# A change to a kernel

A Trainium2 kernel in raw Bass. Each change is traced through the code before it is run; then its result is given, and at the end why.

## The inputs

From the reference program:

~~~python
D_MODEL = 1024
BATCH = 1
SEQ = 256
DEPTH = 2
CHUNK = 64
Q_BLOCK = 128
PLE_DIM = 256
D_FF = 2816
CONV_DIM = 512
CONV_GROUPS = 8
CONV_K = 3
N_HEADS = 8
NOPE_DIM = 128
ROPE_DIM = 64
V_DIM = 128
Q_LORA = 384
KV_LORA = 256
ROPE_THETA = 10000.0
EPS = 1e-6
QK_DIM = NOPE_DIM + ROPE_DIM
ATTN_SCALE = QK_DIM ** -0.5
IN_SPLITS = (CONV_DIM, CONV_DIM, CONV_DIM, Q_LORA, KV_LORA, ROPE_DIM, D_MODEL, D_MODEL)
IN_COLS = sum(IN_SPLITS)
GLA_HEADS = 4
GLA_DK = D_MODEL // 2 // GLA_HEADS
GLA_DV = D_MODEL // GLA_HEADS
GLA_GATE_RANK = 16
GLA_TAU = 16.0
GLA_CHUNK = 64
NSA_HEADS = 16
NSA_GROUPS = 4
NSA_HPG = NSA_HEADS // NSA_GROUPS
NSA_HEAD_DIM = D_MODEL // NSA_HEADS
CMP_BLOCK = 32
CMP_STRIDE = 16
CMP_HIDDEN = 256
SLC_BLOCK = 64
SLC_TOP_N = 16
WINDOW = 512
ROPE_THETA_2 = 500000.0
ROT_DIM = NSA_HEAD_DIM // 4
N_EXPERTS = 16
N_EXPERT_GROUPS = 4
EXPERTS_PER_GROUP = N_EXPERTS // N_EXPERT_GROUPS
TOP_K = 2
D_FF_EXPERT = D_MODEL // 4
DN_ALPHA = (2 * DEPTH) ** 0.25
def setup_inputs(seed=0):
    out = dict(first_inputs(seed))
    for name, value in second_inputs(seed + 1).items():
        if name != "x":
            out[name + "_2"] = value
    return out
def setup_inputs(seed=0):
    import zlib
    import numpy as np
    out = dict(_drawn_inputs(seed))
    spreads = {}
    factors = {'nsa_cmp_pe_2': 2.721}
    for name, (base, spread) in spreads.items():
        noise = np.random.default_rng([zlib.crc32(name.encode()), seed]).standard_normal(out[name].shape)
        drawn = base * np.exp(spread * noise) if base else spread * noise
        out[name] = __import__('jax').numpy.asarray(drawn.astype(out[name].dtype))
    for name, factor in factors.items():
        out[name] = (out[name] * factor).astype(out[name].dtype)
    return out
~~~

## The kernel

This version passes the check below. Parts that the changes do not touch are left out, as marked.

~~~python
import math
from contextlib import ExitStack, contextmanager
import numpy as np
import concourse.bass as bass
from concourse import mybir
F32 = mybir.dt.float32
F32R = mybir.dt.float32r
BF16 = mybir.dt.bfloat16
I32 = mybir.dt.int32
ALU = mybir.AluOpType
ACT = mybir.ActivationFunctionType
AX = mybir.AxisListType
P = 128
T = 256
TT = T // P
D = 1024
KD = D // P
# ... lines 18 to 26 left out
LOW = 32
# ... lines 28 to 39 left out
SIDE = 256
FF_TRIPS = DFF // SIDE
HB = DFF // P
# ... lines 43 to 46 left out
QUADS = 3
ROWS_OF_QUADS = QUADS * P
# ... lines 49 to 53 left out
UNIT_HALVES = (slice(0, UNIT // 2), slice(UNIT // 2, UNIT))
PI = math.pi
TURN_PARTS = (6.25, 0.03125, 0.0019350051879882812, 2 * PI - 6.25 - 0.03125 - 0.0019350051879882812)
# ... lines 57 to 63 stand in the diff
              earlier=128, more=EG * EG * SPARE, places=2 * EG, spare=SPARE * (EG - 1))
MASK_COLS = 2 * 3 * P
# ... lines 66 to 69 left out
def offsets(widths):
    at, out = 0, {}
    for name, n in widths.items():
        out[name] = (at, n)
        at += n
    return out, at
# ... lines 76 to 84 left out
def constants():
    c = np.zeros((P, CONST_COLS), np.float32)
    def put(name, a):
        o, n = CONST_AT[name]
        c[:, o:o + n] = np.asarray(a, np.float32).reshape(a.shape[0], n)
# ... lines 90 to 115 left out
    seen = end[None, None, :] <= pos[:, :, None]
# ... lines 117 to 124 left out
    more = np.where(g[None, :, None] < g[:, None, None], SLOT * np.arange(1, SPARE + 1)[None, None], 4.0 * T)
    put("more", np.broadcast_to(more.reshape(1, -1), (P, EG * EG * SPARE)))
    put("places", np.broadcast_to(np.concatenate([SLOT * g, SLOT * (EG - 1 - g)])[None], (P, 2 * EG)))
    put("spare", np.broadcast_to(np.repeat(np.arange(SPARE), EG - 1)[None], (P, SPARE * (EG - 1))))
    return c
def rows(w):
    return w.reshape(w.shape[0] // P, P, w.shape[1]).transpose(1, 0, 2)
def unit(w):
    w = rows(w)
    u = np.zeros((P, UNIT), np.float32)
    u[:, :w.shape[1] * w.shape[2]] = w.reshape(P, -1)
    return u
def halves(w):
    return [unit(w[:, c:c + SIDE]) for c in range(0, w.shape[1], SIDE)]
def feed_forward_units(gate, up, down):
    out = []
    for i in range(gate.shape[1] // SIDE):
        s = slice(i * SIDE, (i + 1) * SIDE)
# ... lines 143 to 148 stand in the diff
        def ffn(n):
            gu = a[f"ffn{n}_w_gu"][l]
# ... lines 151 to 153 left out
        b, c, v, q, kv, kr, gc, gm = np.split(w, np.cumsum([CONV, CONV, CONV, QL, KVL, ROPE, D]), axis=1)
        half = ROPE // 2
        units += [unit(q[:, :SIDE]), unit(q[:, SIDE:]), unit(kv),
                  unit(np.concatenate([np.tile(kr[:, :half], (1, 2)), np.tile(kr[:, half:], (1, 2))], 1))]
        units += halves(c) + halves(v) + halves(b) + halves(gc) + halves(gm)
# ... lines 159 to 162 left out
        units += [unit(np.concatenate([r1, r2], 1)), unit(nope[:, :512]), unit(nope[:, 512:])]
        ukv = a["w_ukv"][l].reshape(KVL, NH, NOPE + VD)
        units += [unit(ukv[:, :, :NOPE].reshape(KVL, -1)), unit(ukv[:, :, NOPE:].reshape(KVL, -1))]
        units += [unit(a["w_conv_out"][l][:, :512]), unit(a["w_conv_out"][l][:, 512:])]
        units += halves(a["w_mla_out"][l]) + halves(a["w_o"][l])
        units += ffn(2)
        units += [unit(a["w_ple_proj"][l][:, :512]), unit(a["w_ple_proj"][l][:, 512:])]
        units += halves(a["w_ple_gate"][l])
    w = a["gla_w_in_2"][0]
# ... lines 172 to 178 stand in the diff
    q = q.reshape(D, NHEADS, DH)[:, NSA_HEADS].reshape(D, NHEADS * DH)
    units += [unit(kc), unit(vc)] + halves(q)
    for name in ("nsa_w_cmp_k1_2", "nsa_w_cmp_v1_2"):
        w1 = a[name][0]
        units += [unit(w1[:D]), unit(w1[D:])]
    units += [unit(ks), unit(kw)]
# ... lines 185 to 191 stand in the diff
        return np.concatenate([rows(weights_of(g)).reshape(P, -1) for g in range(EG)], 1)
    sets = []
# ... lines 194 to 199 left out
        for half in range(2):
# ... lines 201 to 203 left out
def small_operands(a):
    s = np.zeros((P, SMALL_COLS), np.float32)
    def put(name, v):
        o, n = SMALL_AT[name]
        s[:v.shape[0], o:o + n] = v.reshape(v.shape[0], n)
# ... lines 209 to 226 left out
    for part in range(0, P, LOW):
# ... lines 228 to 239 left out
class Seen:
    def __init__(self, who, per_trip):
        self.who, self.per_trip, self.count, self.loops = who, per_trip, {}, []
    def more(self, sem, n=1, tag=""):
        key = sem.name + tag
        self.count[key] = self.count.get(key, 0) + n
        return self.at(sem, tag)
    def at(self, sem, tag=""):
        key = sem.name + tag
        value = self.count.get(key, 0)
        for label, trip in self.loops:
            step = self.per_trip.get((self.who, label, key), 0)
            if step:
                value = trip * step + value
        return value
    @contextmanager
    def loop(self, engine, label, trips):
        before = dict(self.count)
# ... lines 258 to 265 left out
def two_blocks(nc, per_trip, stream, expert_sets, consts, masks, smalls, x_in, p_in, pos_in, out):
    n_units = stream.shape[0]
    with ExitStack() as ctx:
        def sb(name, shape, dt=F32):
# ... lines 270 to 277 left out
        x32 = sb("x32", [P, KD, T])
# ... lines 279 to 295 left out
        y_hi, y_lo = y_both[:, 0], y_both[:, 1]
# ... lines 297 to 304 left out
        def psa_of(bank):
            return psa[:, bank, :]
# ... lines 307 to 388 left out
        x_flat = [t[:].rearrange("p k t -> p (k t)") for t in (x_hi, x_lo)]
        one_hot = x_flat[0][:, 0:TT * ROWS_OF_QUADS].rearrange("p (a s) -> p a s", a=TT)
        one_hot_f = one_hot.bitcast(F32)
        one_hot_t = x_flat[1][:, 0:QUADS * T].rearrange("p (q t) -> p q t", q=QUADS)
        slots_x = view(0, KD, ROWS_OF_QUADS)
# ... lines 394 to 401 stand in the diff
        run_banks = [[psd_of(0), psa_of(0), psa_of(1)], [psd_of(1), psd_of(2), psd_of(3)]]
        turn_banks = [psa_of(2)[:, 0:T], psa_of(3)[:, 0:T], psa_of(2)[:, T:2 * T], psa_of(3)[:, T:2 * T]]
        scatter_banks = [psd_of(0), psa_of(0), psa_of(1), psa_of(2)]
        n_tok = x32[:].rearrange("p k t -> p (k t)").rearrange("p (a d) -> p a d", a=TT)
# ... lines 406 to 410 left out
        turn_rest = [psd_of(1), psd_of(2), psd_of(3), psa_of(3)]
# ... lines 412 to 492 left out
        first_normal, second_normal = sem("first_normal"), sem("second_normal")
        turned = sem("turned")
        even_normed, odd_normed = sem("even_normed"), sem("odd_normed")
        token_hi = sem("token_hi")
        tile_out = sem("tile_out")
        logits_out, token_lo = sem("logits_out"), sem("token_lo")
# ... lines 499 to 514 left out
        block = ctx.enter_context(nc.Block())
        def pair(bank):
# ... lines 517 to 526 stand in the diff
            return n_tok[:, tt, 512 * half:512 * half + 512].rearrange("p (a t) -> p a t", a=2)
        def hidden_banks(trip):
# ... lines 529 to 531 left out
        def four(half, acc=psa):
            return acc[:, 2 * half:2 * half + 2, :].rearrange("p a (b t) -> p (a b) t", b=2)
        @block.sync
        def _(sp):
# ... lines 536 to 540 left out
            def fetch(at):
                s = ring[0] % SLOTS
                ring[0] += 1
                for c, landed in zip(UNIT_HALVES, (raw_full[s], raw_rest[s])):
                    sp.wait_ge(lo_done, seen.more(lo_done))
                    sp.dma_start(raw[:, s, c], stream[at, :, c]).then_inc(landed, 16)
            def experts(units_before, layer):
                for n in range(SETS):
# ... lines 549 to 553 left out
                    elif n >= PLACES:
                        sp.wait_ge(set_done, layer * SETS + n - PLACES + 1)
                    sp.dma_start(moe_w[:, EG * place:EG * place + EG, :].rearrange("p g c -> p (g c)"),
                                 expert_sets[layer * SETS + n]).then_inc(set_in[place], 16)
# ... lines 558 to 575 left out
        def _(pool):
# ... lines 577 to 585 left out
            def number_slots():
# ... lines 587 to 595 left out
                        j += n
                ins.then_inc(ids_ready, 1)
# ... lines 598 to 612 stand in the diff
            ins.then_inc(pads_zeroed, 1)
            pool.wait_ge(queries_copied, 1)
# ... lines 615 to 623 left out
            for t in range(2 * NHEADS):
                pool.wait_ge(share_ready, t + 1)
# ... lines 626 to 632 stand in the diff
            seen.more(unit_done, SLOTS, "result")
            ring = [0]
# ... lines 635 to 637 left out
            def split_hi():
# ... lines 639 to 642 left out
                act.activation(w_hi[:, s, UNIT_HALVES[0]], raw[:, s, UNIT_HALVES[0]], ACT.Copy).then_inc(hi_done, 1)
                act.wait_ge(raw_rest[s], seen.more(raw_rest[s], 16))
                act.activation(w_hi[:, s, UNIT_HALVES[1]], raw[:, s, UNIT_HALVES[1]], ACT.Copy).then_inc(hi_done, 1)
            def split_x(pieces, src, hi, to=0):
                for a, b in pieces:
                    act.wait_ge(x32_ready, seen.more(x32_ready))
                    act.activation(hi[:, to + a:to + b, :], src[:, a:b, :], ACT.Copy).then_inc(xh_ready, 1)
            def operand_piece(j, gains, hi):
                act.wait_ge(norm_in, seen.more(norm_in))
                for k in (2 * j, 2 * j + 1):
                    ins = act.activation(hi[:, k, :], h[:, k, :], ACT.Copy, scale=gains[:, k:k + 1])
# ... lines 654 to 666 left out
            def half_squares(half):
                k = slice(4 * half, 4 * half + 4)
# ... lines 669 to 671 left out
            def inverse_root(mean_square, features=D, eps=EPS):
# ... lines 673 to 676 left out
            def token_norm(i, z, banks, split=False):
# ... lines 678 to 680 left out
                act.activation(tok_rstd, tok_rstd, ACT.Exp, scale=-0.5).then_inc(tok_rstd_ready, 1)
                act.wait_ge(shift_ready, seen.more(shift_ready))
# ... lines 683 to 690 stand in the diff
                        c = i * KD + k
# ... lines 692 to 697 left out
                def high(j):
                    lo, hi = PIECES[j]
                    act.activation(x_hi[:, lo:hi, :], h[:, lo:hi, :], ACT.Copy).then_inc(xh_ready, 1)
# ... lines 701 to 704 left out
                for j in (0, 2):
                    act.wait_ge(even_normed, seen.more(even_normed))
# ... lines 707 to 712 stand in the diff
                step(act.activation(rs, tok_mv[:, tt, 1:2], ACT.Ln, bias=LN_EPS / ALPHA ** 2))
                act.activation(rs, rs, ACT.Exp, scale=-0.5).then_inc(tok_rstd_ready, 1)
                act.wait_ge(shift_ready, seen.more(shift_ready))
# ... lines 716 to 721 stand in the diff
                        c, t0 = i * KD + k, (k % 2) * T + tt * P
                        ins = act.activation(h[:, k, tt * P:tt * P + P], banks[pair_of][:, t0:t0 + P], ACT.Identity,
# ... lines 724 to 738 left out
            def feed_forward(gains, to, ahead=False):
                split_hi()
                inverse_root(psa[:, 3, 0:T])
                act.preload_act_table(ACT.Silu)
                for i in range(FF_TRIPS):
                    acc = hidden_banks(i)
                    act.wait_ge(unit_done, seen.more(unit_done, tag="result"))
                    act.activation(act_gate[:], acc[:, 0:2, T:2 * T], ACT.Copy).then_inc(low_copied, 1)
# ... lines 747 to 750 left out
                    act.activation(side[:, 0, :], acc[:, 2, T:2 * T], ACT.Copy).then_inc(low_copied, 1)
                    act.wait_ge(unit_done, seen.more(unit_done, tag="result"))
                    act.activation(side[:, 1, :], acc[:, 3, T:2 * T], ACT.Copy).then_inc(low_copied, 1)
                    split_hi()
                    act.wait_ge(side_ready, seen.more(side_ready))
                    act.activation(hid_both[:, 2 * i:2 * i + 2, 0, :], side[:], ACT.Copy).then_inc(hid_hi, 1)
                for u in range(FF_TRIPS):
# ... lines 758 to 760 left out
                    for b in LAST_IN_UNIT[u]:
                        if b % 2 == 1:
                            operand_piece(b // 2, gains, to)
# ... lines 764 to 773 stand in the diff
                        act.wait_ge(quad_out, seen.more(quad_out))
# ... lines 775 to 778 left out
                    act.activation(moe_gate[:, q, :], run_banks[e % 2][q][:, 0:SIDE], ACT.Silu).then_inc(moe_silu, 1)
                def hidden_copied(i):
                    act.wait_ge(moe_turned, seen.more(moe_turned))
                    act.activation(hid[:, i // QUADS, i % QUADS, :], turn_banks[i % 4], ACT.Copy).then_inc(moe_hid_copied, 1)
                def out_hi(half):
                    for q in range(QUADS):
# ... lines 785 to 788 left out
                        act.activation(y_h[:, q, 512 * half:512 * half + 512], run_banks[half][q],
                                       ACT.Copy).then_inc(moe_out_hi, 1)
                def copied(n):
# ... lines 792 to 794 left out
                    for i in range(2):
                        act.activation(copies[n % 2][:, 2 * i, :],
                                       moe_w[:, bass.ds(groups[i] + EG * (n % PLACES), 1), :].rearrange("p a c -> p (a c)"),
                                       ACT.Copy).then_inc(act_copied, 1)
# ... lines 799 to 805 stand in the diff
                    c = (2 if last else 0) * KD + k
                    act.activation(slots_x[:, k, :], gather_banks[k][:, 0:ROWS_OF_QUADS], ACT.Identity,
# ... lines 808 to 814 left out
                act.activation(one_hot_t[:, 0:2, :], psa[:, 3, :].rearrange("p (q t) -> p q t", q=2), ACT.Copy)
                act.activation(one_hot_t[:, 2, :], psd[:, 3, 0:T], ACT.Copy).then_inc(one_hot_copied, 1)
# ... lines 817 to 834 left out
            def attention(items, probs, probs_t):
                act.preload_act_table(ACT.Exp)
                for t in range(items + 4):
                    if 0 <= t - 2 < items:
                        act.wait_ge(t_done, seen.more(t_done))
                        act.activation(probs_t[t % 2], psd[:, t % 2, 0:384], ACT.Copy).then_inc(pt_ready, 1)
# ... lines 841 to 848 left out
                    if 0 <= t - 4:
                        i = t - 4
                        act.wait_ge(pv_done, seen.more(pv_done))
                        act.activation(y_hi[:, i, :], psd[:, 2 + i % 2, 0:T], ACT.Copy).then_inc(xh_ready, 1)
# ... lines 853 to 856 left out
            for l in range(DEPTH):
# ... lines 858 to 878 left out
                act.activation(g_conv, g_conv, ACT.Sigmoid).then_inc(act_out, 1)
# ... lines 880 to 882 left out
                act.activation(g_mla, g_mla, ACT.Sigmoid).then_inc(act_out, 1)
                units(1)
                units(2, lambda j: act.activation(q_n[:, 4 * j:4 * j + 4, :], four(j), ACT.Copy).then_inc(act_evac, 1))
                units(1, lambda j: act.activation(keys_n, psd[:].rearrange("p a (b t) -> p (a b) t", b=2),
                                                  ACT.Copy).then_inc(act_evac, 1))
# ... lines 888 to 893 left out
                act.activation(x_hi[:, 6:8, :], p_all[:, bass.ds(l * 2, 2), :], ACT.Copy).then_inc(act_out, 1)
                feed_forward(gain("ple"), y_hi, ahead=True)
                units(2, lambda j: act.activation(g_mla[:, 4 * j:4 * j + 4, :], four(j), ACT.Copy).then_inc(gate_out, 1),
# ... lines 897 to 900 left out
                for j in range(4):
# ... lines 902 to 905 left out
                    act.activation(gj, gj, ACT.Sigmoid).then_inc(gate_out, 1)
# ... lines 907 to 954 left out
            for a in range(2):
# ... lines 956 to 960 left out
                act.activation(by_block(y_hi, a)[:, :, 60:62], pe_both, ACT.Copy).then_inc(xh_ready, 1)
            units(2)
            act.wait_ge(pe_to_act, seen.more(pe_to_act))
            act.activation(nsa_gates, psd[:, 0, 0:96].rearrange("p (a c) -> p a c", a=2),
                           ACT.Sigmoid).then_inc(mix_known, 1)
# ... lines 966 to 990 left out
            act.activation(nsa_pt, four(1, psd), ACT.Copy).then_inc(pt_copied, 1)
            for t in range(0, items + 6, 2):
# ... lines 993 to 998 left out
                if t >= 8 and t % 4 == 0:
                    i = (t - 8) // 4
                    act.wait_ge(o_summed, seen.more(o_summed))
                    act.activation(y_hi[:, i, :], psd[:, 2 + i % 2, 0:T], ACT.Copy).then_inc(xh_ready, 1)
                if 0 <= t - 2 < items:
                    act.wait_ge(t_done, seen.more(t_done))
                    act.activation(nsa_probs_t[:, (t - 2) % 4], psd[:, 0, 0:384], ACT.Copy).then_inc(pt_ready, 1)
# ... lines 1006 to 1011 left out
        def _(dve):
# ... lines 1013 to 1022 left out
            def split_lo():
                s = ring[0] % SLOTS
                ring[0] += 1
                for c in UNIT_HALVES:
                    dve.wait_ge(hi_done, seen.more(hi_done))
                    dve.tensor_tensor(w_lo[:, s, c], raw[:, s, c], w_hi[:, s, c], ALU.subtract).then_inc(lo_done, 1)
            def split_lo_half(half):
                s, c = ring[0] % SLOTS, UNIT_HALVES[half]
                dve.wait_ge(hi_done, seen.more(hi_done))
                dve.tensor_tensor(w_lo[:, s, c], raw[:, s, c], w_hi[:, s, c], ALU.subtract).then_inc(lo_done, 1)
                ring[0] += half
            def split_x(pieces, src, hi, lo, to=0):
                for a, b in pieces:
                    dve.wait_ge(xh_ready, seen.more(xh_ready))
                    dve.tensor_tensor(lo[:, to + a:to + b, :], src[:, a:b, :], hi[:, to + a:to + b, :],
                                      ALU.subtract).then_inc(x_ready, 1)
# ... lines 1039 to 1056 left out
            def token_norm(i, z, banks, chunks, split=False):
# ... lines 1058 to 1064 left out
                for tt in range(TT):
                    dve.tensor_scalar(normal(tt, 0), z(tt, 0), tok_mv[:, tt, 0:1], tok_rstd[:, tt:tt + 1],
                                      ALU.subtract, ALU.mult).then_inc(first_normal, 1)
# ... lines 1068 to 1099 left out
            def feed_forward(gains, to, ahead=False):
# ... lines 1101 to 1103 left out
                for i in range(FF_TRIPS):
# ... lines 1105 to 1120 left out
                    dve.tensor_tensor(hid_both[:, k, 1, :], side[:], hid_both[:, k, 0, :], ALU.subtract).then_inc(hid_ready, 1)
                def output(b):
                    if b < KD - 1:
                        dve.wait_ge(bank_done, seen.more(bank_done))
                    else:
                        dve.wait_ge(unit_done, seen.at(unit_done, "result"))
# ... lines 1127 to 1151 left out
            def attention(items, scale, probs):
                for t in range(items + 5):
                    if 0 <= t - 5:
                        i = t - 5
                        dve.wait_ge(xh_ready, seen.more(xh_ready))
                        dve.tensor_tensor(y_lo[:, i, :], psd[:, 2 + i % 2, 0:T], y_hi[:, i, :],
                                          ALU.subtract).then_inc(o_done, 1)
# ... lines 1159 to 1185 left out
            for l in range(DEPTH):
# ... lines 1187 to 1305 left out
                dve.tensor_tensor(x_lo[:, 6:8, :], p_all[:, bass.ds(l * 2, 2), :], x_hi[:, 6:8, :],
                                  ALU.subtract).then_inc(x_ready, 1)
# ... lines 1308 to 1370 left out
            dve.tensor_tensor(gla_t.rearrange(by_chunk, c=CHUNK),
                              b_c[:, :, CHUNK - 1:CHUNK].broadcast_to([P, n_c, CHUNK]), b_c,
                              ALU.subtract).then_inc(for_act, 1)
# ... lines 1374 to 1438 left out
            split_x(PIECES[0:2], x32, y_hi, y_lo)
            two_heads_normed(1)
            split_x(PIECES[2:4], x32, y_hi, y_lo)
            def tile_norm(tt, z):
# ... lines 1443 to 1447 left out
                                         ALU.mult).then_inc(shift_ready, 1)
# ... lines 1449 to 1454 stand in the diff
                    dve.wait_ge(turned, seen.more(turned))
# ... lines 1456 to 1461 left out
            def projection_norm(i):
# ... lines 1463 to 1465 left out
                for half in range(2):
                    dve.wait_ge(tile_out, seen.more(tile_out))
                    moments_of([(0, psa_of(half))], half)
# ... lines 1469 to 1474 stand in the diff
                tile_norm(1, projected)
# ... lines 1476 to 1478 left out
            def compared(score, n_x):
                def at(t, mine):
                    v = t[:, 0:n_x * EG].rearrange("p (x e) -> p x e", e=EG)
                    v = v.unsqueeze(3) if mine else v.unsqueeze(2)
                    return v.broadcast_to([P, n_x, EG, EG])
                full = slice(0, n_x * EG * EG)
# ... lines 1485 to 1487 left out
                return at(score, False), at(score, True), gt, ge, gt3, ge3, lower
# ... lines 1489 to 1501 left out
                step(dve.tensor_reduce(r_win, unbeaten, AX.X, ALU.min))
# ... lines 1503 to 1516 stand in the diff
                    if i >= QUADS:
                        dve.wait_ge(moe_turned, seen.more(moe_turned))
                    dve.scalar_tensor_tensor(moe_side[:, q, :], moe_gate[:, q, :], slot_gates[:, q, e:e + 1],
                                             run_banks[e % 2][q][:, SIDE:2 * SIDE], ALU.mult, ALU.mult).then_inc(moe_hid, 1)
# ... lines 1521 to 1528 left out
                def out_lo(half):
                    c = slice(512 * half, 512 * half + 512)
                    for q in range(QUADS):
                        dve.wait_ge(moe_out_hi, seen.more(moe_out_hi))
                        dve.tensor_tensor(y_l[:, q, c], run_banks[half][q], y_h[:, q, c].bitcast(F32),
                                          ALU.subtract).then_inc(moe_out_lo, 1)
# ... lines 1535 to 1550 left out
                near, far = (const("places").rearrange("p (n g) -> p n g", n=2)[:, i].unsqueeze(1).broadcast_to([P, TT, EG])
# ... lines 1552 to 1569 left out
                                      ALU.is_equal).then_inc(slots_known, 1)
                step(dve.tensor_tensor(r_upto_tile, const("spare").rearrange("p (d g) -> p d g", g=EG - 1),
# ... lines 1572 to 1578 stand in the diff
                    c = (2 if last else 0) * KD + k
                    dve.tensor_scalar(slots_x[:, k, :], gather_banks[k][:, 0:ROWS_OF_QUADS], small("ln_g")[:, c:c + 1],
# ... lines 1581 to 1597 left out
                dve.tensor_tensor(own_parts[:, :, 1], r_own, own_parts[:, :, 0].bitcast(F32),
                                  ALU.subtract).then_inc(gates_ready, 1)
# ... lines 1600 to 1632 left out
            def block_low(a):
# ... lines 1634 to 1638 left out
                dve.tensor_tensor(by_block(y_lo, a)[:, :, 60:62], pe_both, by_block(y_hi, a)[:, :, 60:62],
                                  ALU.subtract).then_inc(x_ready, 1)
# ... lines 1641 to 1664 left out
            by_head = "p (a h) -> p a h"
# ... lines 1666 to 1717 left out
            dve.tensor_tensor(rows_s, rows_s, top.unsqueeze(2).broadcast_to([P, nrow, 16]),
                              ALU.subtract).then_inc(for_act, 1)
# ... lines 1720 to 1740 left out
            def nsa_scale(t):
                i, branch, side_of = t // 4, t % 4 // 2, t % 2
# ... lines 1743 to 1745 left out
                part = nsa_probs[:, t % 4, 0:P]
                dve.tensor_scalar(part, part, nsa_share[:, t % 4, 0:1], gate, ALU.mult, ALU.mult).then_inc(share_ready, 1)
            for t in range(0, items + 6, 2):
# ... lines 1749 to 1762 left out
                if t >= 8 and t % 4 == 0:
                    i = (t - 8) // 4
                    dve.wait_ge(xh_ready, seen.more(xh_ready))
                    dve.tensor_tensor(y_lo[:, i, :], psd[:, 2 + i % 2, 0:T], y_hi[:, i, :],
                                      ALU.subtract).then_inc(o_done, 1)
# ... lines 1768 to 1772 left out
        def _(pe):
# ... lines 1774 to 1786 left out
            def product(out, w, x, first, last, weights_move=False):
                (wh, wl), (xh, xl) = w, x
                for n, (a, b) in enumerate(((wh, xh), (wh, xl), (wl, xh))):
                    lhs, rhs = (b, a) if weights_move else (a, b)
                    ins = pe.matmul(out, lhs, rhs, start=first and n == 0, stop=last and n == 2,
                                    skip_group_check=True)
                return ins
            def parts(s, a, b):
                return w_hi[:, s, a:b], w_lo[:, s, a:b]
            def by_pieces(s, outs, x, ready):
                for piece in PIECES:
                    pe.wait_ge(ready, seen.more(ready))
# ... lines 1799 to 1804 left out
            def columns(outs, nk, x, k0=0, first_wait=(), ready=x_ready):
                s = take()
                n = len(outs)
                if first_wait == STARTS:
                    by_pieces(s, outs, x, ready)
                    return
                for j, out in enumerate(outs):
                    for k in range(nk):
                        if j == 0 and k in first_wait:
                            pe.wait_ge(ready, seen.more(ready))
# ... lines 1815 to 1820 left out
            x, y = (x_hi, x_lo, x_both), (y_hi, y_lo, y_both)
            def dense(n, nk, blocks, operand, signal=evac, first_wait=(), k0=0, bank=0,
                      acc=psa, ready=x_ready):
                banks = max(1, blocks // 2)
                for j in range(n):
                    settle(4 // banks - 1)
                    b0 = 2 * ((bank + j * banks) % 4)
                    columns([block_of(b0 + i, acc) for i in range(blocks)], nk, operand, k0,
                            first_wait if j == 0 else (), ready)
# ... lines 1830 to 1838 left out
            def keep_warm(n, bank):
                for _ in range(n):
                    pe.matmul(bank, zero[:, 0:P], zero[:], start=True, stop=True, skip_group_check=True)
            def residual(out, tt, ks, first=False):
                for n, k in enumerate(ks):
                    pe.matmul(out[:, n * P:n * P + P], h[:, k, tt * P:tt * P + P], ident,
                              start=first and n == 0, stop=False, is_transpose=True, skip_group_check=True)
            def projected_residual(bank):
                tt, half = bank // 2, bank % 2
# ... lines 1848 to 1857 stand in the diff
                for piece in range(4):
                    half, ready = piece % 2, (first_normal, second_normal)[piece % 2]
                    pe.wait_ge(ready, seen.more(ready))
                    k0 = 4 * half + 2 * (piece // 2)
                    for k in (k0, k0 + 1):
                        c = (k % 2) * T + tt * P
                        ins = pe.transpose(banks[k // 2][:, c:c + P], n_tok[:, tt, k * P:k * P + P], ident)
                        if k % 2 == 1:
                            ins.then_inc(turned, 1)
            def logits(tt):
                w = small("w_router").rearrange("p (k e) -> p k e", k=KD)
                for j, pair_of in enumerate((0, 2, 1, 3)):
                    ready = (even_normed, odd_normed)[j % 2]
                    pe.wait_ge(ready, seen.more(ready))
# ... lines 1872 to 1875 left out
            def out_projection(first_wait=(), ready=x_ready, late_residual=False):
                s = take()
                projected_tile(s, 0, 0, first_wait, ready)
                projected_tile(s, 0, 1).then_inc(unit_done, 1)
# ... lines 1880 to 1886 stand in the diff
                    projected_residual(3)
                for j in range(1, 4):
                    if j == 3:
                        turn_tile(0, turn_psd)
                    projected_tile(places[j - 1], j, 1).then_inc(unit_done, 1)
                logits(0)
                keep_warm(3, turn_psd[3])
                turn_tile(1, turn_psd)
                logits(1).then_inc(logits_out, 1)
            def token_norm(banks):
                keep_warm(12, banks[3])
                for half, ready in enumerate((first_normal, second_normal)):
                    for tt in range(TT):
                        pe.wait_ge(ready, seen.more(ready))
                        for k in range(4 * half, 4 * half + 4):
                            c = (k % 2) * T + tt * P
                            ins = pe.transpose(banks[k // 2][:, c:c + P], n_tok[:, tt, k * P:k * P + P], ident)
                            if tt == 1 and k % 2 == 1:
                                ins.then_inc(turned, 1)
            def feed_forward(operand=x):
                def gate_up(acc, part, waits=()):
                    def high(j, ks):
                        for k in ks:
                            pe.matmul(acc[:, 2 * part + j, :], parts(s, (2 * k + j) * P, (2 * k + j + 1) * P)[0],
                                      operand[2][:, :, k, :], start=k == 0, stop=False, skip_group_check=True)
                    def low(j, ks):
                        for k in ks:
                            ins = pe.matmul(acc[:, 2 * part + j, 0:T], parts(s, (2 * k + j) * P, (2 * k + j + 1) * P)[1],
# ... lines 1915 to 1939 left out
                hid_before = seen.at(hid_ready)
                for u in range(FF_TRIPS):
                    s = take()
                    first, after = PER_UNIT * u, PER_UNIT * u + PER_UNIT
                    for b in range(first // HB, (after - 1) // HB + 1):
                        out = output_bank(b)
                        here = range(max(first, b * HB), min(after, b * HB + HB))
                        for place in here:
                            k, at = place - b * HB, place - first
# ... lines 1949 to 1953 left out
                            pe.matmul(out, parts(s, at * P, at * P + P)[0], hid_both[:, k], start=k == 0, stop=False,
                                      skip_group_check=True)
                        for place in here:
                            k, at = place - b * HB, place - first
                            ins = pe.matmul(out[:, 0:T], parts(s, at * P, at * P + P)[1], hid_both[:, k, 0, :],
# ... lines 1959 to 1964 left out
                seen.more(hid_ready, FF_TRIPS)
# ... lines 1966 to 1972 stand in the diff
                pe.matmul(psa[:, 1, 0:n], tri, r_won, start=True, stop=False, skip_group_check=True)
                pe.matmul(psa[:, 1, EG:n], every, r_won[:, 0:EG], start=False, stop=False, skip_group_check=True)
                for tt in range(TT):
# ... lines 1976 to 1986 stand in the diff
                            ins.then_inc(gathered, 1)
                for half in range(2):
# ... lines 1989 to 1997 stand in the diff
                                       for d in range(QUADS)]
# ... lines 1999 to 2004 left out
                def weights_of(n, q, j, k):
                    place, c = n % PLACES, slice(512 * k, 512 * k + 512)
# ... lines 2007 to 2023 left out
                def gate_up(e, m, behind=None):
# ... lines 2025 to 2028 left out
                    for q in range(QUADS):
                        if e == 0 and m == 0 and q == 2:
                            pe.wait_ge(slots_act, seen.at(slots_act) + 1)
# ... lines 2032 to 2072 left out
                pe.wait_ge(slots_act, seen.at(slots_act) + K_SETS - 1)
                pe.wait_ge(slots_dve, seen.at(slots_dve) + K_SETS - 1)
# ... lines 2075 to 2151 left out
            for l in range(DEPTH):
                feed_forward()
                for j, n in enumerate((2, 1, 2, 1)):
                    dense(1, KD, n, x, first_wait=STARTS if j == 0 else (), bank=j)
# ... lines 2156 to 2182 left out
                dense(1, 4, 4, x, first_wait=(0,), acc=psd)
# ... lines 2184 to 2202 left out
                dense(2, KD, 2, y, signal=None, first_wait=(KD - 2, KD - 1), ready=o_done)
                settle()
                dense(2, KD, 2, y, signal=None, bank=2)
                dense(4, KD, 2, x, signal=None, first_wait=STARTS)
# ... lines 2207 to 2209 left out
                pe.wait_ge(norm_in, seen.at(norm_in) - 2)
                dense(2, 2, 4, x, signal=gate_out, k0=6)
                settle(1)
                for j in range(4):
                    if j == 2:
                        settle()
                    dense(1, KD, 2, y, signal=None, first_wait=STARTS if j == 0 else (), bank=j)
# ... lines 2217 to 2221 left out
            dense(1, KD, 2, x, first_wait=STARTS)
# ... lines 2223 to 2226 left out
            for k in range(KD):
                part = slice(LOW * (k % 4), LOW * (k % 4) + LOW)
# ... lines 2229 to 2317 left out
            def mixing_gates(j):
                ready = (even_normed, odd_normed)[j % 2]
                pe.wait_ge(ready, seen.more(ready))
# ... lines 2321 to 2514 left out
~~~

## The check

Each version is built for the chip and then run in the instruction-level simulator with its race detector on. The run must end, and the outputs must be finite and agree with the reference within bounds. A version can fail by a data race, a semaphore race, a deadlock, NaN or inf, wrong values, a read of memory that it has not written, or a refusal by the build. The simulator fills memory that was never written with NaN and refuses most reads of bytes that still belong to an earlier tile.

## Change 1, to the kernel above

~~~diff
--- before.py
+++ after.py
@@ -57,7 +57,6 @@
 HALVES = [(0, 4), (4, 8)]
 PIECES = [(0, 2), (2, 4), (4, 6), (6, 8)]
 STARTS = (0, 2, 4, 6)
-TOKEN_PARTS = [(half, tt) for half in range(2) for tt in range(2)]
 NSA_HEADS = [8 * (j // 4) + 4 * half + j % 4 for j in range(NHEADS // 2) for half in range(2)]
 CONSTS = dict(ident=128, ones=128, same_chunk=128, rot=128, cosk=256, sink=256,
               cosc=60, sinc=60, cmask=64, any_key=2, inv_freq=1, lower=16,
@@ -143,6 +142,8 @@
         out += [unit(gate[:, s]), unit(up[:, s])]
     by_output = rows(down).reshape(P, HB, KD, P).transpose(0, 2, 1, 3).reshape(P, FF_TRIPS, UNIT)
     return out + [by_output[:, u] for u in range(FF_TRIPS)]
+def quarters(w):
+    return [unit(w[r:r + 512, c:c + 512]) for c in range(0, w.shape[1], 512) for r in range(0, w.shape[0], 512)]
 def weight_stream(a):
     units = []
     for l in range(DEPTH):
@@ -172,7 +173,7 @@
     nk, nv = GH * GDK, GH * GDV
     q, k, v, _, r = np.split(w, np.cumsum([nk, nk, nv, GRANK]), axis=1)
     units += halves(q) + halves(k) + [unit(v[i * SIDE:(i + 1) * SIDE]) for i in range(4)] + halves(r)
-    units += halves(a["gla_w_out_2"][0])
+    units += quarters(a["gla_w_out_2"][0])
     w = a["nsa_w_in_2"][0]
     n = NG * DH
     q, kc, vc, ks, vs, kw, vw, _ = np.split(w, np.cumsum([NHEADS * DH] + [n] * 6), axis=1)
@@ -185,7 +186,7 @@
     vv = np.concatenate([vs, vw], 1)
     units += [unit(vv[:512]), unit(vv[512:])]
     by_head = a["nsa_w_out_2"][0].reshape(NHEADS, DH, D)[NSA_HEADS].reshape(NHEADS * DH, D)
-    units += halves(by_head)
+    units += quarters(by_head)
     return np.stack(units)
 def expert_stream(a):
     def all_groups(weights_of):
@@ -394,8 +395,8 @@
         hid = view(3072, EG, QUADS, 2 * P)
         moe_gate, moe_side = (x32[:].rearrange("p k t -> p (k t)")[:, c:c + QUADS * SIDE].rearrange(
             "p (q c) -> p q c", q=QUADS) for c in (0, QUADS * SIDE))
-        token_h, token_l = (t[:].rearrange("p k t -> p (k t)").rearrange("p (a d) -> p a d", a=TT)
-                            for t in (y_hi, y_lo))
+        token_h, token_l = ((u[:, TT * ROWS_OF_QUADS:TT * ROWS_OF_QUADS + D],
+                             t[:].rearrange("p k t -> p (k t)")[:, 0:D]) for u, t in zip(x_flat, (y_hi, y_lo)))
         y_h, y_l = y_parts[:, 0], y_parts[:, 1]
         token_banks = [psd_of(1), psd_of(2), psd_of(3), psa_of(3)]
         gather_banks = [psd_of(0), psa_of(0), psa_of(1), psa_of(2), psd_of(1), psd_of(2), psd_of(3), psa_of(3)]
@@ -517,10 +518,6 @@
             return psa[:, bank, :].rearrange("p (a t) -> p a t", a=2)
         def projected(tt, half):
             return psa[:, 2 * tt + half, :].rearrange("p (a t) -> p a t", a=2)
-        def projected_block(j, tt):
-            return block_of_bank(psa_of(2 * tt + j // 2), j % 2)
-        def block_of_bank(bank, side_of):
-            return bank[:, side_of * T:side_of * T + T]
         def scattered(tt, half):
             return scatter_banks[2 * half + tt].rearrange("p (a t) -> p a t", a=2)
         def normal(tt, half):
@@ -598,15 +595,8 @@
                 for i, name in enumerate(("earlier", "ones")):
                     ins = pool.tensor_copy(counters[:, i, :], const(name))
                 ins.then_inc(counters_ready, 1)
-            def tokens_lo(layer):
-                for n, (half, tt) in enumerate(TOKEN_PARTS[:3]):
-                    c = slice(512 * half, 512 * half + 512)
-                    pool.wait_ge(token_hi, 4 * layer + n + 1)
-                    pool.tensor_tensor(token_l[:, tt, c], n_tok[:, tt, c], token_h[:, tt, c].bitcast(F32),
-                                       ALU.subtract).then_inc(token_lo, 1)
             pool.wait_ge(arena_free, 1)
             number_slots()
-            tokens_lo(0)
             pool.wait_ge(arena_free, 2)
             for padded in (nsa_hidr, nsa_vc, nsa_kc, nsa_rows, nsa_ks, nsa_kw):
                 ins = pool.memset(padded, 0.0)
@@ -626,7 +616,6 @@
                 part, i, branch = nsa_probs[:, t % 4, P:384], t // 4, t % 4 // 2
                 gate = nsa_gates.rearrange("p a (h r) -> p a h r", r=3)[:, 1, 2 * i + t % 2, 1 + branch:2 + branch]
                 pool.tensor_scalar(part, part, nsa_share[:, t % 4, 1:2], gate, ALU.mult, ALU.mult).then_inc(p_ready, 1)
-            tokens_lo(1)
         @block.scalar
         def _(act):
             seen = Seen("act", per_trip)
@@ -683,8 +672,8 @@
                 for tt in range(TT):
                     act.activation(normal(tt, 1), z(tt, 1), ACT.Identity, scale=tok_rstd[:, tt:tt + 1],
                                    bias=tok_shift[:, tt:tt + 1]).then_inc(second_normal, 1)
-                if i % 2 == 0:
-                    act.preload_act_table(ACT.Sigmoid)
+                seen.more(first_normal, TT)
+                seen.more(second_normal, TT)
                 def scale_and_shift(pair_of):
                     act.wait_ge(turned, seen.more(turned, 2))
                     for k in (2 * pair_of, 2 * pair_of + 1):
@@ -707,6 +696,10 @@
                     high(j)
                     scale_and_shift(j + 1)
                     high(j + 1)
+            def tokens_hi(tt, halves):
+                for half in halves:
+                    c = slice(512 * half, 512 * half + 512)
+                    act.activation(token_h[tt][:, c], n_tok[:, tt, c], ACT.Copy).then_inc(token_hi, 1)
             def tile_norm(i, tt, z, banks):
                 act.wait_ge(moments_known, seen.more(moments_known))
                 rs = tok_rstd[:, tt:tt + 1]
@@ -716,6 +709,11 @@
                 for piece in range(2):
                     act.activation(normal(tt, 1)[:, piece, :], z(tt, 1)[:, piece, :], ACT.Identity, scale=rs,
                                    bias=tok_shift[:, tt:tt + 1]).then_inc(second_normal, 1)
+                act.wait_ge(second_normal, seen.more(second_normal, 2))
+                if tt == 0:
+                    act.wait_ge(first_normal, seen.more(first_normal, 2))
+                    tokens_hi(0, (1, 0))
+                    seen.more(first_normal, 2)
                 for pair_of in (2, 3):
                     act.wait_ge(turned, seen.more(turned, 2))
                     for k in (2 * pair_of, 2 * pair_of + 1):
@@ -764,10 +762,6 @@
                         if b % 4 == 3:
                             half_squares(b // 4)
             def moe(last):
-                def tokens_hi():
-                    for half, tt in TOKEN_PARTS:
-                        c = slice(512 * half, 512 * half + 512)
-                        act.activation(token_h[:, tt, c], n_tok[:, tt, c], ACT.Copy).then_inc(token_hi, 1)
                 def silu(i):
                     e, q = i // QUADS, i % QUADS
                     if q < QUADS - 1:
@@ -799,7 +793,7 @@
                 before = SETS if last else 0
                 act.wait_ge(logits_out, seen.more(logits_out))
                 act.activation(r_s, psd[:, 0, 0:TT * NE], ACT.Exp, scale=-1.0).then_inc(scores_ready, 1)
-                tokens_hi()
+                tokens_hi(1, (0, 1))
                 act.preload_act_table(ACT.Silu)
                 for k in range(0, KD, 2):
                     act.wait_ge(gathered, seen.more(gathered, 1 if k == 0 else 2))
@@ -1449,6 +1443,12 @@
                 for piece in range(2):
                     dve.tensor_scalar(normal(tt, 0)[:, piece, :], z(tt, 0)[:, piece, :], tok_mv[:, tt, 0:1], rs,
                                       ALU.subtract, ALU.mult).then_inc(first_normal, 1)
+            def tokens_lo(tt, halves):
+                for half in halves:
+                    c = slice(512 * half, 512 * half + 512)
+                    dve.wait_ge(token_hi, seen.more(token_hi))
+                    dve.tensor_tensor(token_l[tt][:, c], n_tok[:, tt, c], token_h[tt][:, c].bitcast(F32),
+                                      ALU.subtract).then_inc(token_lo, 1)
             def tile_turned(i, tt, banks):
                 g, b = small("ln_g"), small("ln_b")
                 for pair_of in (0, 1):
@@ -1469,6 +1469,7 @@
                 tile_norm(0, projected)
                 dve.wait_ge(unit_done, seen.at(unit_done, "result"))
                 moments_of([(1, psa_of(2))], 0)
+                tokens_lo(0, (1, 0))
                 tile_turned(i, 0, turn_psd)
                 dve.wait_ge(unit_done, seen.more(unit_done, 2, "result"))
                 moments_of([(1, psa_of(3))], 1)
@@ -1503,14 +1504,6 @@
             def moe(last):
                 by_token = "p (a e) -> p a e"
                 x_e = "p (x e) -> p x e"
-                def last_token_lo():
-                    half, tt = TOKEN_PARTS[3]
-                    c = slice(512 * half, 512 * half + 512)
-                    dve.wait_ge(token_hi, seen.more(token_hi, 4))
-                    dve.wait_ge(token_lo, seen.more(token_lo, 3))
-                    dve.tensor_tensor(token_l[:, tt, c], n_tok[:, tt, c], token_h[:, tt, c].bitcast(F32),
-                                      ALU.subtract).then_inc(token_lo, 1)
-                    seen.more(token_lo)
                 def hidden(i):
                     e, q = i // QUADS, i % QUADS
                     dve.wait_ge(moe_silu, seen.more(moe_silu))
@@ -1572,7 +1565,7 @@
                                        r_spare[:, 1:EG].unsqueeze(1).broadcast_to([P, SPARE, EG - 1]), ALU.is_ge))
                 step(dve.tensor_reduce(r_group, r_upto_tile, AX.X, ALU.add))
                 dve.tensor_copy(run_group, r_group).then_inc(runs_known, 1)
-                last_token_lo()
+                tokens_lo(1, (0, 1))
                 beats(r_b, TT * NE // EG, r_rank)
                 for k in range(1, KD, 2):
                     dve.wait_ge(gathered, seen.more(gathered, 2))
@@ -1848,10 +1841,12 @@
                 residual(psa_of(bank), tt, range(4 * half, 4 * half + 4), first=True)
             def projected_tile(s, j, tt, first_wait=(), ready=x_ready):
                 t0 = slice(tt * P, tt * P + P)
-                for k in range(KD):
+                half, upper = j // 2, KD // 2 * (j % 2)
+                for n in range(KD // 2):
+                    k = upper + n
                     if k in first_wait:
                         pe.wait_ge(ready, seen.more(ready))
-                    ins = product(projected_block(j, tt), parts(s, k * SIDE, k * SIDE + SIDE),
+                    ins = product(psa_of(2 * tt + half), parts(s, n * 512, n * 512 + 512),
                                   (y_hi[:, k, t0], y_lo[:, k, t0]), False, k == KD - 1, True)
                 return ins
             def turn_tile(tt, banks):
@@ -1880,7 +1875,7 @@
                 places = []
                 for j in range(1, 4):
                     places.append(take())
-                    ins = projected_tile(places[-1], j, 0)
+                    ins = projected_tile(places[-1], j, 0, first_wait if j == 1 else (), ready)
                     if j % 2 == 1:
                         ins.then_inc(tile_out, 1)
                 if late_residual:
@@ -1966,7 +1961,7 @@
                 seen.more(norm_in, 4)
             def moe():
                 tri, every = counters[:, 0, :], counters[:, 1, :]
-                keep_warm(8, psa_of(2))
+                keep_warm(11, psa_of(2))
                 pe.wait_ge(counters_ready, seen.more(counters_ready))
                 pe.wait_ge(group_won, seen.more(group_won))
                 n = TT * EG
@@ -1976,11 +1971,14 @@
                     ins = pe.matmul(psa[:, 1, n:n + EG], every, r_won[:, tt * EG:tt * EG + EG], start=False, stop=tt == 1,
                                     skip_group_check=True)
                 ins.then_inc(ranked, 1)
-                keep_warm(5, psa_of(2))
-                def gather(half, tt, part, parts_known):
-                    pe.wait_ge(parts_known, seen.more(parts_known))
+                keep_warm(8, psa_of(2))
+                his, los = seen.at(token_hi), seen.at(token_lo)
+                seen.more(token_hi, 4)
+                seen.more(token_lo, 4)
+                def gather(half, tt, part, parts_known, known):
+                    pe.wait_ge(parts_known, known + (2 if tt == 0 else 3 + half))
                     for k in range(4 * half, 4 * half + 4):
-                        ins = pe.matmul(gather_banks[k][:, 0:ROWS_OF_QUADS], part[:, tt, k * P:k * P + P],
+                        ins = pe.matmul(gather_banks[k][:, 0:ROWS_OF_QUADS], part[tt][:, k * P:k * P + P],
                                         one_hot[:, tt, :], start=tt == 0 and part is token_h,
                                         stop=tt == 1 and part is token_l, skip_group_check=True)
                         if tt == 1 and part is token_l:
@@ -1989,9 +1987,9 @@
                     for tt in range(TT):
                         if half == 0:
                             pe.wait_ge(slots_known, seen.more(slots_known))
-                        gather(half, tt, token_h, token_hi)
+                        gather(half, tt, token_h, token_hi, his)
                     for tt in range(TT):
-                        gather(half, tt, token_l, token_lo)
+                        gather(half, tt, token_l, token_lo, los)
                     if half == 0:
                         pe.wait_ge(runs_known, seen.more(runs_known))
                         first_group = [pe.value_load(run_group[0:1, d:d + 1], min_val=0, max_val=EG - 1)
~~~

### Trace

1. Diff in order.
- `TOKEN_PARTS` goes.
- `quarters` is added, and the GLA and NSA output weights are streamed as 512x512 units instead of 1024x256.
- `token_h`/`token_l` become pairs: tile 0 in x_hi/x_lo columns 768:1792, tile 1 in y_hi/y_lo columns 0:1024.
- `projected_block` and `block_of_bank` go.
- Pool loses `tokens_lo`.
- ACT: `token_norm` loses a Sigmoid preload and gains `seen.more` on `first_normal`/`second_normal`. `tokens_hi(tt, halves)` is added. `tile_norm` gains waits and the tile 0 copy. `moe` copies only tile 1.
- DVE: `tokens_lo(tt, halves)` is added, called in `projection_norm` and `moe`. `last_token_lo` goes.
- PE: `projected_tile` does four k with 512 columns into `psa_of(2 * tt + half)`. `first_wait` also goes to j = 1. Warm counts grow. `gather` waits on absolute values.

2. Are the weights paired with the right k? `quarters` loops c outside r, so units are (c0,r0), (c0,r512), (c512,r0), (c512,r512). PE uses `half, upper = j // 2, KD // 2 * (j % 2)`: j=0 gives half 0, k 0..3; j=1 half 0, k 4..7; j=2 half 1, k 0..3; j=3 half 1, k 4..7. `rows` on 512 rows gives [P,4,512], 2048 columns, and `n * 512` picks chunk n, rows upper*128 + n*128. The pairing agrees. Unit count stays at four per matrix, so the stream length and ring are unchanged.

3. Is the wider matmul legal? With `weights_move` True the stationary operand is y[:, k, t0], 128x128, and the moving one 128x512; the output is 512 fp32, one 2 KiB bank. The Trainium skill's TensorE page allows a 128x512 moving operand for all dtypes, with output up to one bank. `start` is False because `residual(..., first=True)` opens each bank. `stop` falls on k = 7, reached only at j odd, the last unit for each half.

4. Can bank 3 be accumulated before its residual? Bank 3 is tt=1, half 1, first used at j=2 of the second loop, after `if late_residual: projected_residual(3)`. Within `out_projection`, bank 2 is first touched by `projected_tile(s, 0, 1)`; the old block 0 of tile 1 lay in that same bank 2, at the same place in the queue.

5. Are the y pieces waited for? Formerly j=0, tt=0 covered all k. Now j=0 sees k 0..3 and j=1, tt=0 sees k 4..7 with `first_wait if j == 1 else ()`. With STARTS the order is 0, 2 then 4, 6; with (6, 7) both fall in j=1. No wait is repeated or lost, and `projected_tile(s, 0, 1)` between them reads only k 0..3. For tt=1 and j≥2 the waits are behind on the same queue.

6. Do `tile_out` and `unit_done` still mean complete banks? `tile_out` fires at j=1 and j=3 of tt=0: bank 0 complete after j=1, bank 1 after j=3, matching `moments_of([(0, psa_of(half))], half)`. `moments_of([(1, psa_of(2))], 0)` needs tile 1 units j=0 and 1. Formerly bank 2 also took exactly j=0 and 1, so the unchanged `unit_done` count carries the same meaning. Bank 3 takes j=2, 3 as before.

7. What does the tuple unpacking give? The generator over zip(x_flat, (y_hi, y_lo)) yields first (x_hi part, y_hi part), then (x_lo part, y_lo part). Thus token_h[0] is x_hi, token_h[1] y_hi, token_l[0] x_lo, token_l[1] y_lo. The end column 1792 is under 2048. `one_hot` takes x_hi 0:768; `one_hot_t` takes 3*256 = 768 columns of x_lo from 0. All are disjoint.

8. Could the early tile 0 copy overwrite something still read? Out-projection reads y, and x is not its operand. ACT reaches `tokens_hi(0, ...)` behind `moments_known`, from DVE, which waited `tile_out` at j=3; every earlier PE read of x precedes that matmul, and matmuls complete in program order by the TensorE page. DVE writes x_lo after the same events. Views of x in the unprinted buffer lines cannot be checked; nothing printed shows a conflict.

9. Tile 0 handshake. ACT counts for the first projection: `second_normal` 2, `first_normal` 2, then `seen.more(first_normal, 2)` for tile 1 and `second_normal` 4 at tt=1. Producers: two pieces per tile on each engine, 4 and 4. `token_norm` adds TT = 2 on each engine, and ACT now adds 2 and 2, so the second projection starts at 6 and waits for 8. No drift. Half 0 of tile 0 was written by DVE and is copied only after `first_normal` 2; half 1 after ACT's own `second_normal`, which covers same-engine write-to-read.

10. Can it deadlock? DVE issues `first_normal` in `tile_norm(0, projected)`, waits `unit_done`, takes bank 2 moments, then waits `token_hi`. ACT needs `moments_known`, `shift_ready` and `first_normal` 2, all already issued, and its own `second_normal` 2 before posting `token_hi`. PE's `unit_done` for j=1 precedes `turn_tile(0)` and needs neither. No cycle. `tokens_lo(0, (1, 0))` follows ACT's order (1, 0), so count 1 is half 1 and count 2 half 0.

11. Tile 1. ACT waits `logits_out`, which follows `turn_tile(1)`; that waited both normal semaphores for tile 1, so n_tok tile 1 is visible. PE has also finished reading y, so writing y_hi 0:1024 is ordered. DVE subtracts after `token_hi` 3 and 4, so y_lo is covered too.

12. Gather counts. `his` and `los` are taken before `seen.more(..., 4)`. Tile 0 waits base+2, tile 1 base+3+half. Producers post 1 and 2 for tile 0, then half 0 as 3 and half 1 as 4. Layer two has base 4. DVE still posts `slots_known` and `runs_known` before `tokens_lo(1, (0, 1))`, so PE's half 0 chain is satisfied.

13. n_tok shares x32 with `moe_gate` and `moe_side`. Do the subtractions finish before these are written? `silu` waits on PE's `quad_out`, behind gathers that waited `token_lo` up to base+4.

14. Removed Pool work carried the waits on `token_hi`. The following memsets still have `pool.wait_ge(arena_free, 2)`. The lost Sigmoid preload was under `i % 2 == 0` in `token_norm`; it changes no data. `keep_warm(11)` and `keep_warm(8)` write psa bank 2, which is read before `logits_out`, earlier on the same chain.

15. Forecast. No fault is found. The riskiest access is the early write of x_hi/x_lo 768:1792 during the projection; it is closed by `dve.wait_ge(tile_out, seen.more(tile_out))` ahead of `moments_known`. Residual risk lies in unprinted aliases of x and unprinted users of the normal semaphores. The version should pass.

Verdict before the run: it passes the check (chance of passing: 82 in 100).

### Result

The version passed the check. It also gave the right result on a Trainium2 chip.

## Why change 1 passed

A near version failed with a data race:

~~~text
RaceCondition: Single-core race (core 0)
READ(x32) without proper synchronization with prior op WRITE(x32) which is Activation instruction #919, but this READ is only synchronized with Activation instructions through #917.
Prior Instruction I-2419 : ACT Activation out=[dt.float32@x32_set+768:[[2048, 128], [1, 256]]] in=[dt.float32@psa_set+768:[[2048, 128], [1, 256]], dt.float32@stats_set+54:[[64, 128], [1, 1]], dt.float32@stats_set+52:[[64, 128], [1, 1]], 0] func=ActivationFunctionType.Identity  update:S[second_normal]++1
[cut]
~~~

From that version to this one:

~~~diff
--- before.py
+++ after.py
@@ -673,6 +673,6 @@
                     act.activation(normal(tt, 1), z(tt, 1), ACT.Identity, scale=tok_rstd[:, tt:tt + 1],
                                    bias=tok_shift[:, tt:tt + 1]).then_inc(second_normal, 1)
-                if i % 2 == 0:
-                    act.preload_act_table(ACT.Sigmoid)
+                seen.more(first_normal, TT)
+                seen.more(second_normal, TT)
                 def scale_and_shift(pair_of):
                     act.wait_ge(turned, seen.more(turned, 2))
@@ -710,4 +710,5 @@
                     act.activation(normal(tt, 1)[:, piece, :], z(tt, 1)[:, piece, :], ACT.Identity, scale=rs,
                                    bias=tok_shift[:, tt:tt + 1]).then_inc(second_normal, 1)
+                act.wait_ge(second_normal, seen.more(second_normal, 2))
                 if tt == 0:
                     act.wait_ge(first_normal, seen.more(first_normal, 2))
~~~

The weak place is the new tile 0 copy on ACT. `tokens_hi(0, (1, 0))` starts with half 1 of `n_tok`, which ACT itself wrote just before through `normal(tt, 1)` in two pieces. The line that keeps it right is `act.wait_ge(second_normal, seen.more(second_normal, 2))`.

The near version lacks it. The message names I-2419 (Activation #919), an Identity write to `x32_set+768`, 256 wide, from `psa_set+768`, with `second_normal` incremented. That is piece 1 of half 1 of tile 0: columns 768 to 1023, from bank 1. The reader is cut from the message; it is likely the half 1 Copy, since the other printed readers wait: the transpose in `turn_tile` on `second_normal`, and the subtraction in DVE's `tokens_lo` on `token_hi`, which that Copy posts.

The deciding rule is that issue order on one engine does not order a write before a later read; the message shows it if the cut reader is that Copy. The Trainium skill's VectorE page supports it with a measured stale ScalarE accumulator output.

The two `seen.more` lines in `token_norm` keep that wait and the `first_normal` wait exact at the second projection. Without the `first_normal` line, and with one `token_norm` between, its wait there would be for 6, which `token_norm` has already posted (not run on its own; the near version lacks both `seen.more` lines too, but its message names only the `second_normal` write).

The trace in hindsight. The forecast was right. Step 9 decided it: "half 1 after ACT's own `second_normal`" is exactly the order that the near version lacks. Recounted: `second_normal` is awaited at 2 and then 4 in the first projection, stands at 4 + 2 = 6 before the second, and is awaited there at 8 for tile 0 and 10 for tile 1; 768 + 1024 = 1792; four units per matrix; gather waits base+2, +3, +4.

Step 15 named the x_hi/x_lo write as riskiest, while the near version broke at the copy of step 9. Steps 8 and 13 rest partly on left-out lines, and step 9's 6 assumes one `token_norm` between projections, whose call sites are not printed. The passing run settles those doubts for the simulator; the chip's right result shows no harm in the run made there.

To carry over. When a copy is moved on ScalarE to directly behind that engine's own writes of the same bytes, check for a wait on the writes' semaphore, and check that its expected count also includes increments made by other routines between two uses.
